# A change to a kernel

A Trainium2 kernel in raw Bass. Each change is traced through the code before it is run; then its result is given, and at the end why.

## The inputs

From the reference program:

~~~python
D_MODEL = 1024
BATCH = 1
SEQ = 512
DEPTH = 2
N_MIXERS = 2
PLE_DIM = 256
ATT_HEADS = 16
ATT_HEAD_DIM = 64
ATT_WIDTH = ATT_HEADS * ATT_HEAD_DIM
QUERY_BLOCK = 128
REC_HEADS = 8
REC_KEY_DIM = 128
REC_VAL_DIM = 128
REC_WIDTH = REC_HEADS * REC_KEY_DIM
REC_VWIDTH = REC_HEADS * REC_VAL_DIM
CHUNK = 64
N_ATT_LAYERS = (DEPTH + 1) // 2
N_REC_LAYERS = DEPTH // 2
EPS = 1e-6
DEPTH_2 = 1
HEAD_DIM = 64
N_HEADS_A = 8
N_HEADS_B = 8
WIDTH_A = N_HEADS_A * HEAD_DIM
WIDTH_B = N_HEADS_B * HEAD_DIM
ROPE_DIM = HEAD_DIM // 4
ROPE_THETA = 500000.0
IDX_HEADS = 8
IDX_DIM = 64
TOPK_MAX = 256
BLOCK_Q = 128
D_FF = 4 * D_MODEL
IN_SPLITS = (WIDTH_A, WIDTH_A, WIDTH_A,
             WIDTH_B, WIDTH_B, WIDTH_B,
             IDX_HEADS * IDX_DIM, IDX_DIM,
             IDX_HEADS,
             D_MODEL, D_MODEL)
IN_COLS = sum(IN_SPLITS)
_drawn_inputs = setup_inputs
def setup_inputs(seed=0):
    out = dict(first_inputs(seed))
    for name, value in second_inputs(seed + 1).items():
        if name != "x":
            out[name + "_2"] = value
    return out
def setup_inputs(seed=0):
    import zlib
    import numpy as np
    out = dict(_drawn_inputs(seed))
    spreads = {}
    factors = {'b_ada_2': 4.807, 'g_post_mix_2': 3.677, 'g_pre_ffn_2': 3.712, 'g_post_ffn_2': 3.82}
    for name, (base, spread) in spreads.items():
        noise = np.random.default_rng([zlib.crc32(name.encode()), seed]).standard_normal(out[name].shape)
        drawn = base * np.exp(spread * noise) if base else spread * noise
        out[name] = __import__('jax').numpy.asarray(drawn.astype(out[name].dtype))
    for name, factor in factors.items():
        out[name] = (out[name] * factor).astype(out[name].dtype)
    return out
~~~

## The kernel

This version passes the check below. Parts that the changes do not touch are left out, as marked.

~~~python
from contextlib import ExitStack
import numpy as np
import concourse.bass as bass
from concourse import mybir
P = 128
T = 512
TT = T // P
D = 1024
KT = D // P
G = 512
HD = 64
NEG = -3.0e38
# ... lines 13 to 21 left out
GATE_A = [3, 7, 0, 4, 1, 5, 2, 6]
GATE_B = [3, 7, 0, 4, 1, 5, 2, 6]
TREE = {4: 0, 8: 128, 16: 192, 32: 224, 64: 240, 128: 248}
KOFF = [0, 128, 384, 768]
REC_UNITS = [(0, 1), (2, 3), (4, 5), (6, 7), (8,), (9, 10), (11, 12), (13,)]
# ... lines 27 to 33 stand in the diff
I32 = mybir.dt.int32
ALU = mybir.AluOpType
ACT = mybir.ActivationFunctionType
AX = mybir.AxisListType
TV = "DDDDAADDADDAA"
# ... lines 39 to 44 left out
STAGES = [
    ("tv0", "AAAA", 2, 0, 0), ("v0", "AAAA", 2, 0, 0), ("fl0", "A", 0, 0, 0), ("q0", "A" * 8, 4, 0, 0), ("ka0", "AAAA", 2, 0, 0),
    ("kb0", "AAAAA", 2, 0, 0), ("ada_c", "A", 0, 0, 0), ("g0", "", 4, 0, 0),
# ... lines 48 to 70 left out
PRODUCTS = [("B11", "A11", 1), ("T1", "S1", 5), ("B22", "S4", 3), ("T3", "S3", 7), ("B21", "A12", 2), ("T2", "S2", 6), ("T4", "A22", 4)]
LAST_OF_K0, LAST_OF_K1 = 2 * 3 + 1, 2 * 4 + 1
def tiles_done(step):
    return (STK_AHEAD + sum(a + b for a, b in STK_DENSE[:step + 1])) // KT
def gate_bank(l, m):
# ... lines 76 to 81 stand in the diff
    def __init__(self, eng, sem):
        self.eng, self.sem, self.n = eng, sem, 0
    def mark(self, ins):
        self.n += 1
# ... lines 86 to 88 left out
    def after(self, ins):
        self.mark(ins)
        self.wait()
def build(nc, a):
    ctx = ExitStack()
    with ctx:
# ... lines 95 to 101 left out
        at = {x: slots_at + 4 * 4096 * j for j, x in enumerate("ABCD")}
        slot = {x: slots[:, 4096 * j:4096 * j + 4096] for j, x in enumerate("ABCD")}
        feat = {x: slot[x][:, :].rearrange("p (k t) -> p k t", k=KT) for x in "ABCD"}
        tok = {x: slot[x][:, :].rearrange("p (t d) -> p t d", t=TT) for x in "ABCD"}
# ... lines 106 to 125 left out
        grow = sb("gain_row", [P, D])
        mask_at = nc.sbuf_base
        mask = sb("causal_mask", [P, T])
        ident = sb("ident", [P, P])
# ... lines 130 to 159 left out
        tok_p = slot["C"][:, 0:1024].rearrange("p (t d) -> p t d", t=TT)
        junk = [slot["C"][:, 2048 + D * j:3072 + D * j] for j in range(2)]
        mod_rows = slot["C"][0:48, 1024:1152]
# ... lines 163 to 169 left out
        strict_neg = grow[:, 0:P]
        t_at = {1: at["C"], 2: at["C"] + 8192, 3: at["D"], 4: at["D"] + 8192}
# ... lines 172 to 186 left out
        def product_sum(j, m):
            if j in (2, 3):
                return tok["B"][:, m, (j - 2) * G:(j - 1) * G]
            if j in (4, 5):
                return tok["B"][:, 2 + m, (j - 4) * G:(j - 3) * G]
            return feat["A"][:, {1: 0, 6: 2, 7: 4}[j] + m, :]
        stk_att = [slot["A"][:, 1024 * (r + 1):1024 * (r + 2)].rearrange("p (e c) -> p e c", e=2) for r in range(3)]
        stk_home = [tok["C"][:, 2 * r:2 * r + 2, 0:G] for r in range(2)]
# ... lines 195 to 203 left out
        r_tree = wl[:, 0:4, :].rearrange("p a (b c) -> p (a b) c", b=2)
        r_kt = [wl[:, 4 + e, 0:384] for e in range(2)]
        r_st = [[wl[:, 4 + e, 384:512]] + [wl[:, 6, (2 * e + j) * P:(2 * e + j + 1) * P] for j in range(2)] for e in range(2)]
        r_junk = wl[:, 7, 0:2 * P]
# ... lines 208 to 214 stand in the diff
        ps = ctx.enter_context(nc.psum_tensor("banks", [P, 8, 512], F32))
        w_landed = [sem(f"w_landed{s}") for s in range(SLOTS)]
        w_split, w_ready, w_free = sem("w_split"), sem("w_ready"), sem("w_free")
        bank_full, free = sem("bank_full"), {"A": sem("free_act"), "D": sem("free_dve")}
# ... lines 219 to 222 left out
        S = {}
        def sg(name):
            if name not in S:
                S[name] = sem(name)
            return S[name]
# ... lines 228 to 265 left out
        for name, count in (("v0", 1), ("q0", 2), ("ka0", 1)):
# ... lines 267 to 269 left out
        by_tiles("g0")
# ... lines 271 to 305 left out
        def _(sp):
# ... lines 307 to 332 left out
            first = [2 * D, 2 * D + G, 0, G, D, D + G]
            for k in range(2):
                sp.dma_start(x_cols[:, k, :], a["c_x_cols"][k * P:k * P + P, :]).then_inc(sg(f"first_in{k}"), 16)
                s = slot_of() if k == 0 else 0
                sp.dma_start(raw[0][:, k, :], win0[k * P:k * P + P, first[0]:first[0] + G]).then_inc(sg(f"first_in{k}"), 16)
# ... lines 338 to 403 left out
        def _(pool):
# ... lines 405 to 463 left out
        def _(pe):
# ... lines 465 to 523 left out
            def groups(name, count, kinds, skip=0, **kw):
                n0, c0 = BASE[name][0] + 4 * skip, BASE[name][1] + 2 * skip
                for g in range(count):
                    group(n0 + 4 * g, c0 + 2 * g, kinds, **kw)
            def turn(n, t, src, ready):
                pe.wait_ge(*ready)
                for b in range(2):
                    wait_bank(n + b)
                    for k in range(4):
                        f = (4 * b + k) * P
                        tr = pe.transpose(bank(n + b)[:, k * P:k * P + P], src[:, t, f:f + P], ident[:, :])
                    tr.then_inc(bank_full, 1)
            def first_turns(name, ready):
                for t in range(2):
                    turn(BASE[name][0] + TV_T[t], t, tok["D"], (ready, t + 1))
            def norm_and_values(name, ready):
                n0, c, _, _ = BASE[name]
                def part(m, ch, k0=0, kn=4):
# ... lines 542 to 546 left out
                for ch in range(2):
                    for m in range(2):
# ... lines 549 to 553 left out
                        if (ch, m) == (1, 1):
                            part(1, 1, 0, 1)
                            turn(n0 + TV_T[2], 2, tok["D"], (ready, 3))
                            part(1, 1, 1, 3).then_inc(bank_full, 1)
                        elif ch == 1:
                            part(m, ch).then_inc(bank_full, 1)
                        else:
                            part(m, ch)
                turn(n0 + TV_T[3], 3, tok["D"], (ready, 4))
                for m in range(2, 4):
                    pe.wait_ge(*emptied(n0 + TV_T[m] + 1))
                    wait_bank(n0 + TV_V[m])
                    mm = part(m, 0)
                    if m == 3:
                        mm.then_inc(w_free, 1)
                    part(m, 1).then_inc(bank_full, 1)
            def beside(x, tile, k):
                c = BASE[x][1] + tile // 2
                cut = slice(tile % 2 * P, tile % 2 * P + P)
                if k == 0:
                    pe.wait_ge(sg(x + "_free"), tile + 1)
                    pe.wait_ge(w_ready, c - 1)
                w_h, w_l = beside_h[c % SLOTS][:, k, cut], beside_l[c % SLOTS][:, k, cut]
                pe.matmul(ps[:, 7, :], w_h, xh[:, k, :], start=k == 0, stop=False)
                pe.matmul(ps[:, 7, :], w_h, xl[:, k, :], start=False, stop=False)
                mm = pe.matmul(ps[:, 7, :], w_l, xh[:, k, :], start=False, stop=k == 7)
                if k == 7:
                    mm.then_inc(sg(x + "_full"), 1)
# ... lines 582 to 584 left out
            def attention_scores(x, bias, q_of, k_of, t):
                i, r = divmod(t, 3)
                if t >= 2:
                    pe.wait_ge(sg(x + "_max"), rows_of_steps(t - 2))
                for q, c in ATT_ROWS[r]:
                    kw = (q + 1) * P
                    banks = [ps[:, 2 * (t % 2) + e, c:c + kw] for e in range(2)]
                    for e in range(2):
                        hs = slice(HD * e, HD * e + HD)
                        mm = pe.matmul(banks[e], q_of(i)[hs, q * P:q * P + P], k_of(i)[hs, 0:kw], start=True, stop=not bias)
                        if not bias and (q, c) == ATT_ROWS[r][-1]:
                            mm.then_inc(sg(x + "_scores"), 1)
                    if bias:
                        for e in range(2):
                            hs = slice(HD * e, HD * e + HD)
                            mm = pe.matmul(banks[e], sel_neg[hs, 2 * i + e:2 * i + e + 1].broadcast_to([HD, P]), bias_k[hs, 0:kw],
# ... lines 601 to 607 stand in the diff
                def turns(t):
                    pe.wait_ge(sg(x + "_norm"), rows_of_steps(t))
                    for e in range(2):
                        for c in range(0, ATT_COLS[t % 3], P):
                            mm = pe.transpose(ps[:, 4 + e, c:c + P], probs[e][t % 3][:, c:c + P], ident[:, :])
                    mm.then_inc(sg(x + "_turned"), 1)
                def sums(t):
                    i, r = divmod(t, 3)
                    if r == 0 and i >= 1:
                        pe.wait_ge(sg(x + "_out"), i)
                    pe.wait_ge(sg(x + "_evac"), t + 1)
                    for q, c in ATT_ROWS[r]:
                        for j in range(q + 1):
                            for e in range(2):
                                mm = pe.matmul(ps[HD * e:HD * e + HD, 6, q * P:q * P + P], v_of(j, 2 * i + e),
                                               turned[:, e, c + j * P:c + j * P + P], start=j == 0, stop=j == q)
                    if r == 2:
                        mm.then_inc(sg(x + "_summed"), 1)
                def units(n):
# ... lines 627 to 635 stand in the diff
                    if t + 2 < steps:
                        scores(t + 2)
                    turns(t)
                    if ahead and t == steps - 1:
                        ahead()
                    units(dense[t + 1])
                sums(steps - 1)
# ... lines 643 to 661 left out
            def row_of_roots(ch, m):
                if ch == 0 and m == 0:
                    pe.wait_ge(const_in, 16)
                    pe.wait_ge(*emptied(n0))
                    for t in range(TT):
                        mm = pe.matmul(ps[:, 0, t * P:t * P + P], stat[:, 32 + t:33 + t].broadcast_to([P, P]), ident[:, :], start=True, stop=True)
                    mm.then_inc(sg("row_full"), 1)
            groups("v0", 1, False, between=row_of_roots)
# ... lines 670 to 695 left out
            picks = ident[:, :].rearrange("p (q r) -> p r q", q=4)
            for c in range(4):
                mm = pe.matmul(bank(n)[:, 8 * c:8 * c + 8], ada_rows[:, c * P:c * P + P], picks[:, 0:2, :], start=True, stop=True)
            mm.then_inc(bank_full, 1)
            of_fox = (lambda i: feat["A"][:, i, :]), (lambda i: feat["B"][:, i, :])
            def first_fox_scores():
                all_banks_free("outa0")
# ... lines 703 to 710 stand in the diff
                       between=last_pair_turned if l else None)
                if l == 0:
                    pe.wait_ge(sg("g0_free"), KT + 1)
                n = BASE[f"pt{l}"][0]
                pe.wait_ge(sg("p_in"), 16 * (l + 1))
                for k in range(2):
                    wait_bank(n + k)
                    for t in range(TT):
                        tr = pe.transpose(bank(n + k)[:, t * P:t * P + P], tok_p[:, t, k * P:k * P + P], ident[:, :])
                    tr.then_inc(bank_full, 1)
                if l == 1:
# ... lines 722 to 724 left out
                    pe.transpose(bank(n)[:, 0:P], small[:, 0:P], ident[:, :]).then_inc(bank_full, 1)
                groups(f"outb{l}", 1, False, act_h=yh, act_l=yl)
                n0, c0, _, _ = BASE[f"mid{l}"]
# ... lines 728 to 733 left out
                group_by_halves(BASE[f"pg{l}"][0] + 4, BASE[f"pg{l}"][1] + 2, xh, xl, last=gate_bank(l, 7),
                                ahead_of_last=lambda: first_turns(f"tv{l + 1}", sg(f"tv{l + 1}_xn")))
            def turn_output(i, e, b):
                pe.wait_ge(sg("rec_out"), 2 * i + (e + 1))
                for j in range(TT):
                    mm = pe.transpose(ps[:, b, j * P:j * P + P], tok["D"][:, j, (2 * i + e) * P:(2 * i + e + 1) * P], ident[:, :])
# ... lines 740 to 766 left out
            for i in range(4):
                q_, k_ = [feat["A"][:, 2 * i + e, :] for e in range(2)], [feat["C"][:, 2 * i + e, :] for e in range(2)]
                if i < 2:
                    pe.wait_ge(sg("f_ready"), 2 if i == 0 else KT)
                for s in range(8):
# ... lines 772 to 774 left out
                    for e in range(2):
# ... lines 776 to 782 left out
                        for j in range(TT):
                            for b in range(0, P, w if s < 6 else 2 * w):
                                ks, qs = j * P + b, j * P + b + (w if s > 5 else 0)
                                mm = pe.matmul(ps[b:b + w, e, j * w:j * w + w], k_[e][:, ks:ks + w], q_[e][:, qs:qs + w],
# ... lines 787 to 803 left out
                for e in range(2):
                    v0 = (2 * i + e) * P
# ... lines 806 to 810 left out
                for e in range(2):
                    v0 = (2 * i + e) * P
# ... lines 813 to 829 left out
            n, c, _, _ = BASE["qi2"]
# ... lines 831 to 849 left out
            n, c, _, _ = BASE["vb2"]
            for m in range(TT):
# ... lines 852 to 862 left out
                for q in range(1, TT):
                    kw = (q + 1) * P
# ... lines 865 to 904 left out
            def stick_output(t):
# ... lines 906 to 909 left out
                for q, c in STK_ROWS[r]:
                    for j in range(q + 1):
                        for e in range(2):
                            v0 = G + i * P + HD * e
# ... lines 914 to 917 left out
            dense = [0]
# ... lines 919 to 937 left out
            n0, c0, _, _ = BASE["merge2"]
# ... lines 939 to 948 left out
            n0, c, _, _ = BASE["norm3"]
# ... lines 950 to 974 left out
            n, c, _, _ = BASE["ffn"]
# ... lines 976 to 1008 left out
        def _(act):
            A = Chain(act, act_self)
            highs = [0]
            def high(c):
# ... lines 1013 to 1017 left out
                act.activation(wh[s][:, 0:kn, :], raw[s][:, 0:kn, :], ACT.Copy).then_inc(w_split, 1)
            def high_after(name, d=0):
                high(BASE[name][1] + d + 2)
            def empty(n, dst, func=ACT.Copy, **kw):
                act.wait_ge(bank_full, n + 1)
                act.activation(dst, ps[:, n % 8, :], func, **kw).then_inc(free["A"], 1)
# ... lines 1024 to 1027 left out
            def square(name, src, total, to=None):
# ... lines 1029 to 1032 left out
                act.activation(to, src, ACT.Square, scale=1.0 / 32.0, accum_out=total).then_inc(sg(name + "_squared"), 1)
                squares.append((sg(name + "_squared"), 1 + sum(x[0] is sg(name + "_squared") for x in squares)))
            def add_eps(name, x):
                act.wait_ge(*squares[-1])
                act.activation(x, x, ACT.Identity, bias=eps).then_inc(sg(name + "_eps"), 1)
            def root(name, dst, x, bias):
                act.wait_ge(*squares[-1])
                act.activation(dst, x, ACT.Sqrt, bias=bias).then_inc(sg(name + "_root"), 1)
# ... lines 1041 to 1043 left out
            def turned(name, n, t):
                for b in range(2):
                    act.wait_ge(bank_full, n + b + 1)
                    act.activation(xh[:, 4 * b:4 * b + 4, t * P:t * P + P], ps[:, (n + b) % 8, :].rearrange("p (k c) -> p k c", k=4),
                                   ACT.Copy).then_inc(sg(name + "_hi"), 1)
# ... lines 1049 to 1069 left out
            def out_and_ple(l):
                if l == 0:
                    act.wait_ge(sg("fox_out"), 8)
                act.dma_start(tok_p, a["p"][l, 0].rearrange("(t p) d -> p t d", p=P)).then_inc(sg("p_in"), 16)
                if l == 1:
                    act.wait_ge(sg("post0"), TT)
                    act.dma_start(grow[:, :], a["norm_post"][1].partition_broadcast(P)).then_inc(sg("gain_row_in"), 16)
# ... lines 1077 to 1083 left out
                for k in range(2):
                    act.wait_ge(bank_full, n + k + 1)
                    act.activation(p_h[:, k, :], ps[:, (n + k) % 8, :], ACT.Copy).then_inc(sg(f"pt{l}_hi"), 1)
                if l == 1:
                    n = BASE["modt"][0]
                    act.wait_ge(bank_full, n + 1)
                    act.activation(mod_rows, ps[0:48, n % 8, 0:P], ACT.Copy).then_inc(free["A"], 1)
# ... lines 1091 to 1107 left out
                if l == 0:
                    act.dma_start(g_row, a["norm_pre"][1].partition_broadcast(P)).then_inc(sg("rows_in"), 16)
                else:
                    act.wait_ge(sg("mod_out"), 16)
                    act.dma_start(g_row, mods.ap()[1].partition_broadcast(P)).then_inc(sg("rows_in"), 16)
                    act.dma_start(s_row, mods.ap()[0].partition_broadcast(P)).then_inc(sg("rows_in"), 16)
                    act.dma_start(wki, a["c_w_ki"].rearrange("p (k n) -> p k n", k=KT)).then_inc(const_in, 16)
                n0, _, u0, _ = BASE[f"pg{l}"]
                name = f"tv{l + 1}"
                def gate(m):
                    empty_to_ev(gate_bank(l, m), u0 + m, ACT.Sigmoid)
                def square_of_half(m):
                    half, t = divmod(m, 4)
# ... lines 1121 to 1123 left out
                high_after(f"pg{l}", 0)
                for m in range(8):
                    if m == 4:
                        high_after(f"pg{l}", 2)
                    if m == 7:
                        turned(name, BASE[name][0] + TV_T[0], 0)
                        turned(name, BASE[name][0] + TV_T[1], 1)
                        high_after(f"pg{l}", 3)
                    gate(m)
                    if m == 1:
                        high_after(f"pg{l}", 1)
# ... lines 1135 to 1143 left out
                norm_and_values(name, (lambda m: tok["D"][:, m, 0:G]) if l == 0 else (lambda m: tok["C"][:, m, 0:G]))
            def beside(x, tile, dst):
                act.wait_ge(sg(x + "_full"), tile + 1)
                act.activation(dst, ps[:, 7, :], ACT.Copy).then_inc(sg(x + "_free"), 1)
            def attention(x, pairs, side, dense, probs, turned, emptied, first_tile_early=False, ahead_of_last=None):
                steps = 3 * pairs
                def exps(t):
                    for e in range(2):
                        for q, c in ATT_ROWS[t % 3]:
                            x_, k = probs[e][t % 3][:, c:c + (q + 1) * P], 2 * q + e
                            exped[0] += 1
                            act.wait_ge(sg(x + "_max"), exped[0])
                            act.activation(x_, x_, ACT.Exp, scale=-1.0, bias=nmax[:, k:k + 1], accum_out=esum[:, k:k + 1])\
                               .then_inc(sg(x + "_exp"), 1)
                def gate_tiles(last):
                    for tile in range(moved[0], last):
                        if ahead_of_last and tile == KT - 1:
                            ahead_of_last()
                        emptied(tile)
                        if tile % 2:
                            high_after(side, tile // 2)
                    moved[0] = max(moved[0], last)
                exped, moved = [0], [0]
                exps(0)
                exps(1)
                for t in range(steps):
                    if t > 0:
                        gate_tiles(tiles_behind(dense, t - 1))
                    act.wait_ge(sg(x + "_turned"), t + 1)
                    w = ATT_COLS[t % 3]
                    act.activation(turned[:, :, 0:w], ps[:, 4:6, 0:w], ACT.Copy).then_inc(sg(x + "_evac"), 1)
                    if t == 0 and first_tile_early:
                        gate_tiles(tiles_behind(dense, 0))
                    if t + 2 < steps:
                        exps(t + 2)
                gate_tiles(KT)
                act.wait_ge(sg(side + "_free"), KT + 1)
            def gate_of_fox(tile):
                g, th = feat["A"][:, tile, :], feat["B"][:, tile, :]
                act.wait_ge(sg("g0_full"), tile + 1)
                act.activation(g, ps[:, 7, :], ACT.Copy, scale=0.5).then_inc(sg("g0_free"), 1)
                act.wait_ge(sg("g0_free"), tile + 2)
                act.activation(th, g, ACT.Tanh).then_inc(sg("g0_tanh"), 1)
# ... lines 1187 to 1189 left out
            for k in range(KT):
                act.wait_ge(sg(f"first_in{k if k < 2 else k // 2 + 1}"), 32 if k % 4 < 2 else 16)
                act.activation(xh[:, k, :], x_cols[:, k, :], ACT.Copy, scale=gain0[:, k:k + 1]).then_inc(sg("first_hi"), 1)
                if k % 4 == 2:
                    act.wait_ge(w_landed[k // 4], 16)
                act.activation(wh[k // 4][:, k % 4, :], raw[k // 4][:, k % 4, :], ACT.Copy).then_inc(sg("first_hi"), 1)
            highs[0] = 2
            act.dma_start(ident[:, :], a["c_ident"]).then_inc(const_in, 16)
            A.after(act.activation(stat[:, 40:48], c_col, ACT.Silu))
# ... lines 1199 to 1205 stand in the diff
            for m in range(TT):
                square("tv0", h[:, m, :], stat[:, 8 + m:9 + m], to=tok["A"][:, m, :])
                root("tv0", stat[:, 32 + m:33 + m], stat[:, 8 + m:9 + m], eps)
            high(3)
            act.wait_ge(sg("tv0_inv"), TT)
            for m in range(TT):
                empty(BASE["tv0"][0] + m, tok["C"][:, m, 0:G], scale=stat[:, 32 + m:33 + m])
            high_after("v0", 0)
            for m in range(TT):
                empty(BASE["v0"][0] + m, tok["C"][:, m, G:D], scale=stat[:, 32 + m:33 + m])
            high_after("v0", 1)
            n = BASE["fl0"][0]
            act.wait_ge(sg("fl_split"), 1)
            empty(n, feat["B"][:, 6, :], ACT.Identity, bias=bfc)
# ... lines 1220 to 1222 left out
            A.after(act.activation(feat["B"][:, 7, :], feat["B"][:, 7, :], ACT.Exp, scale=-1.0))
            act.activation(feat["B"][:, 7, :], feat["B"][:, 7, :], ACT.Ln, bias=1.0).then_inc(sg("fl_ln"), 1)
            act.preload_act_table_set("exp_and_others")
            empty_groups("q0", 2, lambda m: feat["A"][:, m, :], scale=HD ** -0.5)
            act.wait_ge(sg("fox_bias"), 1)
            empty_groups("ka0", 1, lambda m: feat["B"][:, m, :])
            high_after("kb0", 0)
            for m in range(4):
                empty(kb0_bank(m), feat["B"][:, 4 + m, :])
                if m == 1:
                    empty(ADA_ROWS, ada_rows)
                    act.sem_inc(sg("g0_free"), 1)
            n = BASE["ada_c"][0]
            act.wait_ge(bank_full, n + 1)
# ... lines 1237 to 1243 stand in the diff
            empty_groups("v1", 1, lambda m: tok["D"][:, m, G:D])
            n0, _, u0, _ = BASE["fq1"]
            for m in range(8):
                if m % 4 == 0:
                    high_after("fq1", m // 2)
                empty_to_ev(n0 + m, u0 + m, ACT.Sigmoid)
                if m % 4 == 3:
                    high_after("fq1", m // 2)
# ... lines 1252 to 1255 left out
            act.activation(ada_rows, ps[:, BASE["ada_l"][0] % 8, :], ACT.Copy).then_inc(sg("rows_moved"), 1)
# ... lines 1257 to 1260 left out
            def far(i, e, s):
                w = 1 << s - 1
                act.wait_ge(sg("lev_used"), 16 * i + (2 * s + e + 1))
                for b in range(0, P, 2 * w):
                    ins = act.activation(chunked(r_sc[e], slice(b, b + w), b + w, w), chunked(ps[:, e, 0:TT * w], slice(b, b + w), 0, w), ACT.Copy)
                ins.then_inc(sg("far_kept"), 1)
            act.wait_ge(sg("r_cleared"), 1)
            for i in range(4):
                beside("g1", 2 * i, gate1(2 * i))
                for e in range(2):
                    act.wait_ge(sg("lev_kept"), 12 * i + (e + 11))
                    for b in range(0, P, 32):
                        ins = act.activation(chunked(r_sc[e], slice(b, b + 32), b, 32), chunked(r_near[e], slice(b, b + 32), 0, 32), ACT.Copy)
# ... lines 1274 to 1277 left out
                for e in range(2):
                    act.wait_ge(sg("kd_turned"), 2 * i + (e + 1))
                    act.activation(r_kt[e], ps[:, 3 + e, 0:384], ACT.Copy).then_inc(sg("kd_copied"), 1)
                beside("g1", 2 * i + 1, gate1(2 * i + 1))
                high_after("g1", i)
                for e in range(2):
                    act.wait_ge(sg("rec_full"), 2 * i + (e + 3))
                    for j in range(TT):
                        act.activation(r_junk[:, (4 * e + j) % 2 * P:(4 * e + j) % 2 * P + P], ps[:, 3 + e, j * P:j * P + P],
                                       ACT.Square, accum_out=stat2[:, i * 8 + 4 * e + j:i * 8 + 4 * e + j + 1])\
# ... lines 1288 to 1290 left out
                act.activation(r, r, ACT.Sqrt, bias=eps, scale=1.0 / P).then_inc(sg("o_root"), 1)
# ... lines 1292 to 1295 left out
                for e in range(2):
                    for j in range(TT):
                        ins = act.activation(tok["D"][:, j, (2 * i + e) * P:(2 * i + e + 1) * P], ps[:, 3 + e, j * P:j * P + P],
                                             ACT.Copy, scale=stat2[:, i * 8 + 4 * e + j:i * 8 + 4 * e + j + 1])
# ... lines 1300 to 1304 left out
            def rope_out(g):
                for hh in range(2):
                    act.dma_start(rows_of_heads(straight, g, hh, 0, 16), feat["B"][HD * hh:HD * hh + 16, 4 * g:4 * g + 4, :])\
                       .then_inc(sg("rope_out"), 16)
                    for f in (0, 8):
                        act.dma_start(rows_of_heads(swapped, g, hh, f, 8), feat["B"][HD * hh + 8 - f:HD * hh + 16 - f, 4 * g:4 * g + 4, :])\
                           .then_inc(sg("rope_out"), 16)
            def rope_rows_back(g):
                act.wait_ge(sg("rope_out"), 96 * (g + 1))
                for j, x in enumerate((straight, swapped)):
# ... lines 1315 to 1318 left out
            def roped_back(g):
                act.wait_ge(sg("roped_out"), 16 * (g + 1))
                for hh in range(2):
                    act.dma_start(feat["B"][HD * hh:HD * hh + 16, 4 * g:4 * g + 4, :], rows_of_heads(turned_by_rope, g, hh, 0, 16))\
# ... lines 1323 to 1333 left out
            n, _, u, _ = BASE["qi2"]
# ... lines 1335 to 1342 left out
            for m in range(TT):
# ... lines 1344 to 1346 left out
                for j in range(6):
# ... lines 1348 to 1351 left out
                    kw = (j // 2 + 2) * P
                    act.activation(idx_r[b % 4][:, 0:kw], ps[:, (n + 7 * m + j + 1) % 8, 0:kw], ACT.Relu).then_inc(free["A"], 1)
# ... lines 1354 to 1403 left out
            for t in range(STK_STEPS):
# ... lines 1405 to 1412 left out
                act.activation(stk_turned[:, :, 0:w], ps[:, 4:6, 0:w], ACT.Copy).then_inc(sg("stk_moved"), 1)
# ... lines 1414 to 1423 left out
            n0, _, u0, _ = BASE["merge2"]
# ... lines 1425 to 1436 left out
            act.dma_start(grow[:, :], mods.ap()[2].partition_broadcast(P)).then_inc(sg("gain_row_in"), 16)
            act.dma_start(g_row3, mods.ap()[4].partition_broadcast(P)).then_inc(sg("rows_in"), 16)
            act.dma_start(s_row3, mods.ap()[3].partition_broadcast(P)).then_inc(sg("rows_in"), 16)
# ... lines 1440 to 1451 left out
            def high_by_tiles(k0):
# ... lines 1453 to 1456 left out
                for k in (k0, k0 + 1):
                    act.activation(wh[s][:, k, :], raw[s][:, k, :], ACT.Copy).then_inc(sg("n3_hi"), 1)
# ... lines 1459 to 1478 left out
            act.dma_start(grow[:, :], mods.ap()[5].partition_broadcast(P)).then_inc(sg("gain_row_in"), 16)
            n, c, u, _ = BASE["norm3"]
# ... lines 1481 to 1484 left out
            n, c, u, _ = BASE["ffn"]
            def high_of_t(j, made):
                act.wait_ge(sg("t_made"), made)
                act.activation(t_high[j][:, :, :], t_raw[j][:, :, :], ACT.Copy).then_inc(w_split, 1)
            def high_of_first_columns(c):
# ... lines 1490 to 1493 left out
                act.activation(by_k_h[s][:, :, 0, :], by_k_r[s][:, :, 0, :], ACT.Copy).then_inc(w_split, 1)
            def high_of_y(i):
                act.wait_ge(sg("sums_made"), i + 1)
                left, right, sums = y_parts(0)
                act.activation(sums, y_parts(2)[2], ACT.Copy).then_inc(sg("y_hi"), 1)
                act.activation(right, ev[:, 2:4, :], ACT.Copy).then_inc(sg("y_hi"), 1)
                act.activation(left, ev[:, 0:2, 0:2 * P], ACT.Copy).then_inc(sg("y_hi"), 1)
            for i in range(1, 9):
                if i < 8:
# ... lines 1503 to 1512 left out
                    if i == 7:
                        for m in range(4):
                            act.wait_ge(sg("last_squared"), m + 1)
                            act.activation(xh[:, m, :], ev[:, m, :], ACT.Copy).then_inc(sg("last_hi"), 1)
# ... lines 1517 to 1530 left out
        def _(dve):
# ... lines 1532 to 1561 left out
                V.mark(dve.tensor_tensor(tok["D"][:, t, cut], h[:, t, cut], g[:, cut], ALU.mult))
# ... lines 1563 to 1570 left out
            def first_half(l):
                n = BASE[f"outa{l}"][0]
                dve.wait_ge(sg("gain_row_in"), 16 * (l + 1))
                for m in range(TT):
                    dve.wait_ge(sg(f"outa{l}_squared"), m + 1)
                    dve.tensor_tensor(tok["B"][:, m, 0:G], ps[:, (n + m) % 8, :], grow[:, 0:G], ALU.mult).then_inc(free["D"], 1)
            def gain_of_second_half(l, m):
# ... lines 1578 to 1582 left out
                dve.reciprocal(stat[:, 12 + m:13 + m], stat[:, 12 + m:13 + m]).then_inc(free["D"], 1)
# ... lines 1584 to 1590 left out
            def out_and_ple(l):
# ... lines 1592 to 1595 left out
                    dve.tensor_tensor(p_l[:, k, :], ps[:, (n + k) % 8, :], p_h[:, k, :].bitcast(F32), ALU.subtract).then_inc(free["D"], 1)
# ... lines 1597 to 1600 left out
                n0, _, u0, _ = BASE[f"pg{l}"]
# ... lines 1602 to 1651 left out
            def attention(x, pairs, strip, probs, output, ahead, gate=None, split=None):
                steps = 3 * pairs
                def maxima(t):
                    for e in range(2):
                        dve.wait_ge(sg(x + "_scores"), 2 * t + (e + 1))
                        for q, c in ATT_ROWS[t % 3]:
                            kw, k = (q + 1) * P, 2 * q + e
                            dve.tensor_tensor_reduce(probs[e][t % 3][:, c:c + kw], ps[:, 2 * (t % 2) + e, c:c + kw], strip(q), -1.0,
                                                     -NEG, ALU.add, ALU.min, nmax[:, k:k + 1]).then_inc(sg(x + "_max"), 1)
                def normalised(t):
                    ks = [2 * q + e for q, _ in ATT_ROWS[t % 3] for e in range(2)]
                    a, b = min(ks), max(ks) + 1
                    dve.wait_ge(sg(x + "_exp"), rows_of_steps(t))
                    V.after(dve.reciprocal(rsum[:, a:b], esum[:, a:b]))
                    for q, c in ATT_ROWS[t % 3]:
                        for e in range(2):
                            x_, k = probs[e][t % 3][:, c:c + (q + 1) * P], 2 * q + e
                            dve.tensor_scalar(x_, x_, rsum[:, k:k + 1], None, ALU.mult).then_inc(sg(x + "_norm"), 1)
                maxima(0)
                ahead(0)
                normalised(0)
                maxima(1)
                ahead(1)
                normalised(1)
                ahead(2)
                for t in range(steps):
                    if t + 2 < steps:
                        maxima(t + 2)
                    done = t // 3 - 1 if t % 3 == 0 and t > 0 else None
                    if done is not None:
                        if gate:
                            gate(done)
                        output(done)
                    if 0 < t < steps - 1:
                        normalised(t + 1)
                    if split and done is not None:
                        split(done)
                if gate:
                    gate(pairs - 1)
                ahead(3)
                output(pairs - 1)
                if split:
                    split(pairs - 1)
            def gated_output_of_fox(i):
                g, w = feat["A"][:, i, :], feat["B"][:, i, :]
                dve.wait_ge(sg("fox_summed"), i + 1)
                V.after(dve.tensor_tensor(w, ps[:, 6, :], g, ALU.mult))
                dve.sem_inc(sg("fox_out"), 1)
            def gate_of_fox(i):
                g, w = feat["A"][:, i, :], feat["B"][:, i, :]
                dve.wait_ge(sg("g0_tanh"), i + 1)
                V.after(dve.scalar_tensor_tensor(out=g, in0=w, scalar=1.0, in1=g, op0=ALU.add, op1=ALU.mult))
            def split_of_fox(i):
                w = feat["B"][:, i, :]
                V.after(dve.tensor_copy(yh[:, i, :], w))
                dve.tensor_tensor(yl[:, i, :], w, yh[:, i, :].bitcast(F32), ALU.subtract).then_inc(sg("fox_split"), 1)
# ... lines 1708 to 1711 left out
            def modulation(first, last):
                for n in range(first, last):
# ... lines 1714 to 1727 left out
            def modulation_columns(first, last, sums):
                V.after(dve.tensor_tensor(modc[:, first:last], modc[:, first:last], sums, ALU.add))
# ... lines 1730 to 1755 left out
            for m in range(TT):
                dve.wait_ge(sg("tv0_root"), m + 1)
                dve.reciprocal(stat[:, 32 + m:33 + m], stat[:, 32 + m:33 + m]).then_inc(sg("tv0_inv"), 1)
# ... lines 1759 to 1772 left out
            for m in range(TT):
                x, x_h, x_l = (y[:, 4:8, m * P:m * P + P] for y in (x_cols, xh, xl))
                dve.wait_ge(bank_full, BASE["v0"][0] + m + 1)
                V.after(dve.tensor_copy(x_h, x))
                dve.tensor_tensor(x_l, x, x_h.bitcast(F32), ALU.subtract).then_inc(sg("x_lo"), 1)
            dve.wait_ge(sg("x_lo"), 16)
            V.after(dve.tensor_copy(lbc[:, 0:2, :], lb_in))
            V.after(dve.tensor_tensor(lbc[:, 2, :], lbc[:, 0, :], lbc[:, 1, :], ALU.max))
            dve.tensor_tensor(lbc[:, 3, :], lbc[:, 0, :], lbc[:, 2, :], ALU.subtract)
# ... lines 1782 to 1789 stand in the diff
            V.after(dve.reciprocal(lbc[:, 1, :], lbc[:, 0, :]))
            V.after(dve.tensor_tensor(lbc[:, 3, :], lbc[:, 3, :], lbc[:, 1, :], ALU.mult))
            V.after(dve.tensor_tensor(lbc[:, 4, :], lbc[:, 4, :], lbc[:, 1, :], ALU.mult))
            V.after(dve.tensor_tensor(lbc[:, 1, :], lbc[:, 3, :], lbc[:, 4, :], ALU.add))
            V.after(dve.tensor_tensor(lbc[:, 1, :], lbc[:, 1, :], lbc[:, 3, :], ALU.subtract))
# ... lines 1795 to 1799 left out
            n0, _, u0, _ = BASE["fq1"]
            for m in range(8):
# ... lines 1802 to 1804 left out
                V.after(dve.tensor_scalar(feat["C"][:, m, :], e, lbc[:, 5, m:m + 1], lbc[:, 0, m:m + 1], ALU.mult, ALU.add))
# ... lines 1806 to 1819 left out
            dve.sem_inc(free["D"], 1)
# ... lines 1821 to 1823 left out
            def invert(i):
                dve.wait_ge(sg("o_root"), i + 1)
                dve.reciprocal(stat2[:, 8 * i:8 * i + 8], stat2[:, 8 * i:8 * i + 8]).then_inc(sg("o_inverse"), 1)
# ... lines 1827 to 1836 left out
            for i in range(4):
                q_, k_ = [feat["A"][:, 2 * i + e, :] for e in range(2)], [feat["C"][:, 2 * i + e, :] for e in range(2)]
# ... lines 1839 to 1899 left out
            n, _, u, _ = BASE["qi2"]
            ki_sin, turned = feat["A"][:, 4, :], ps[:, (n + 9) % 8, :].rearrange("p (t c) -> p t c", t=TT)
# ... lines 1902 to 1905 left out
            dve.sem_inc(free["D"], 3)
            V.after(dve.tensor_tensor(ki_raw, ki_raw, ki_sin, ALU.add))
            dve.sem_inc(sg("roped"), 1)
            def index_sums(m):
                for j in range(6):
                    b, q, hh = 6 * m + j, j // 2 + 1, 2 * m + j % 2
                    kw = (q + 1) * P
# ... lines 1913 to 1925 left out
            def choose(q, first=0, last=TOPK // 8):
                kw = (q + 1) * P
# ... lines 1928 to 1999 left out
                        dve.tensor_copy(feat["D"][:, 3 + 4 * j, :], ev[:, j, :]).then_inc(sg("gb2_moved"), 1)
            stick_split(3)
            n0, _, u0, s0 = BASE["merge2"]
# ... lines 2003 to 2011 left out
                        V.after(dve.tensor_tensor(e, e, feat["D"][:, GATE_B[k], :], ALU.mult))
# ... lines 2013 to 2064 left out
            n, c, u, _ = BASE["ffn"]
# ... lines 2066 to 2100 left out
                        dve.sem_inc(free["D"], 1)
# ... lines 2102 to 2117 left out
                dve.tensor_tensor(y, y, ps[:, (n + m) % 8, :], ALU.add).then_inc(free["D"], 1)
            dve.wait_ge(sg("gain_row_in"), 64)
            for t in range(TT):
                dve.wait_ge(*emptied(n + t))
                V.after(dve.tensor_tensor(tok["D"][:, t, 0:G], tok["B"][:, t, 0:G], grow[:, 0:G], ALU.mult))
# ... lines 2123 to 2126 left out
                dve.tensor_tensor(y, y, ps[:, (n + m) % 8, :], ALU.add).then_inc(free["D"], 1)
                dve.wait_ge(*emptied(n + m))
                V.mark(dve.tensor_tensor(tok["D"][:, t, G:D], y, grow[:, G:D], ALU.mult))
            def last_rows(t, c0, c1):
                dve.scalar_tensor_tensor(out=h[:, t, c0:c1], in0=tok["D"][:, t, c0:c1], scalar=stat[:, 12 + t:13 + t], in1=h[:, t, c0:c1],
                                         op0=ALU.mult, op1=ALU.add).then_inc(sg("final"), 1)
# ... lines 2133 to 2204 left out
~~~

## The check

Each version is built for the chip and then run in the instruction-level simulator with its race detector on. The run must end, and the outputs must be finite and agree with the reference within bounds. A version can fail by a data race, a semaphore race, a deadlock, NaN or inf, wrong values, a read of memory that it has not written, or a refusal by the build. The simulator fills memory that was never written with NaN and refuses most reads of bytes that still belong to an earlier tile.

## Change 1, to the kernel above

~~~diff
--- before.py
+++ after.py
@@ -27,7 +27,9 @@
 ATT_ROWS = [[(1, 0), (0, 256)], [(2, 0)], [(3, 0)]]
 ATT_COLS = [384, 384, 512]
 ATT_COUNT = [4, 6, 8]
-FOX_DENSE = [5, 3] + 5 * [3, 2, 3] + 8 * [2]
+FOX_AHEAD = 5
+FOX_DENSE = [(2, 1), (2, 2), (2, 2), (5, 3), (5, 3), (2, 2), (2, 2), (5, 3)] + 4 * [(2, 2)]
+FOX_TWOS = len(FOX_DENSE)
 TOP_DENSE = [5, 3] + 3 * [4, 4, 8] + [4, 4]
 F32 = mybir.dt.float32
 F32R = mybir.dt.float32r
@@ -76,6 +78,12 @@
     return BASE[f"tv{l + 1}"][0] + TV_G if m == 7 else BASE[f"pg{l}"][0] + m
 def rows_of_steps(t):
     return 8 * (t // 3) + ATT_COUNT[t % 3]
+def fox_tiles_done(d):
+    return (FOX_AHEAD + sum(a + b for a, b in FOX_DENSE[:d])) // KT
+def fox_summed_at(d):
+    return [] if d == 0 else list(range(*((2 * d - 3, 2 * d), (2 * d - 2, 2 * d), (2 * d - 2, 2 * d - 1))[d % 3]))
+def fox_pairs_done(d):
+    return [t // 3 for t in fox_summed_at(d) if t % 3 == 2]
 def tiles_behind(dense, t):
     return sum(dense[:t + 2]) // KT
 class Chain:
@@ -208,7 +216,7 @@
         r_near = [wl[:, 7, (2 + e) * P:(3 + e) * P] for e in range(2)]
         bias_k = nc.alloc_sbuf_tensor_at("bias_k", [P, T], F32R, offset=at["D"] + 2048 * 4)
         fox_s = [[ev[:, e, :], ev[:, 2 + e, :], feat["D"][:, 5 + e, :]] for e in range(2)]
-        fox_p = feat["D"][:, 0:2, :]
+        fox_p = [feat["D"][:, 0:2, :], feat["D"][:, 2:4, :], grow[:, :].rearrange("p (e t) -> p e t", e=2)]
         top_s = [[ev[:, e, :], ev[:, 2 + e, :], wl[:, 4 + e, :]] for e in range(2)]
         top_p = wk[:, 4:6, :]
         nmax, esum, rsum = stat[:, 16:24], stat[:, 48:56], stat[:, 56:64]
@@ -601,7 +609,7 @@
                                            start=False, stop=True)
                             if (q, c) == ATT_ROWS[r][-1]:
                                 mm.then_inc(sg(x + "_scores"), 1)
-            def attention(x, pairs, bias, side, dense, probs, turned, q_of, k_of, v_of, begin, ahead=None, first_units=0):
+            def attention(x, pairs, bias, side, dense, probs, turned, q_of, k_of, v_of, begin, ahead=None):
                 steps, unit = 3 * pairs, [0]
                 def scores(t):
                     attention_scores(x, bias, q_of, k_of, t)
@@ -627,9 +635,8 @@
                     for _ in range(n):
                         beside(side, *divmod(unit[0], KT))
                         unit[0] += 1
-                units(first_units)
                 begin()
-                units(dense[0] - first_units)
+                units(dense[0])
                 for t in range(steps):
                     if t > 0:
                         sums(t - 1)
@@ -703,8 +710,45 @@
                 pe.wait_ge(sg("fox_bias"), 1)
                 attention_scores("fox", True, *of_fox, 0)
                 attention_scores("fox", True, *of_fox, 1)
-            attention("fox", 8, True, "g0", FOX_DENSE, fox_s, fox_p, *of_fox,
-                      lambda j, hd: tok["C"][:, j, HD * hd:HD * hd + HD], begin=first_fox_scores, first_units=1)
+            def fox_turns(t):
+                pe.wait_ge(sg("fox_norm"), rows_of_steps(t))
+                for e in range(2):
+                    for c in range(0, ATT_COLS[t % 3], P):
+                        mm = pe.transpose(ps[:, 4 + e, c:c + P], fox_s[e][t % 3][:, c:c + P], ident[:, :])
+                mm.then_inc(sg("fox_turned"), 1)
+            def fox_sums(t):
+                i, r = divmod(t, 3)
+                if r == 0 and i >= 1:
+                    pe.wait_ge(sg("fox_out"), i)
+                pe.wait_ge(sg("fox_evac"), t + 1)
+                for q, c in ATT_ROWS[r]:
+                    for j in range(q + 1):
+                        for e in range(2):
+                            v0 = HD * (2 * i + e)
+                            mm = pe.matmul(ps[HD * e:HD * e + HD, 6, q * P:q * P + P], tok["C"][:, j, v0:v0 + HD],
+                                           fox_p[t % 3][:, e, c + j * P:c + j * P + P], start=j == 0, stop=j == q)
+                if r == 2:
+                    mm.then_inc(sg("fox_summed"), 1)
+            fox_unit = [0]
+            def fox_beside(units):
+                for _ in range(units):
+                    beside("g0", *divmod(fox_unit[0], KT))
+                    fox_unit[0] += 1
+            fox_beside(1)
+            first_fox_scores()
+            fox_beside(FOX_AHEAD - 1)
+            for d, (between_turns, after_turns) in enumerate(FOX_DENSE):
+                for t in fox_summed_at(d):
+                    fox_sums(t)
+                if d + 1 < FOX_TWOS:
+                    attention_scores("fox", True, *of_fox, 2 * d + 2)
+                    attention_scores("fox", True, *of_fox, 2 * d + 3)
+                fox_turns(2 * d)
+                fox_beside(between_turns)
+                fox_turns(2 * d + 1)
+                fox_beside(after_turns)
+            for t in fox_summed_at(FOX_TWOS):
+                fox_sums(t)
             def out_and_ple(l):
                 groups(f"outa{l}", 1, False, act_h=yh, act_l=yl, ready=(sg("rec_split" if l else "fox_split"), 0),
                        tile_ready=None if l else lambda m: (sg("fox_out"), 8 if m == 3 else 7),
@@ -1199,7 +1243,6 @@
             act.sem_inc(sg("c_silu"), 1)
             act.dma_start(wfl, a["c_w_fl"].rearrange("p (k n) -> p k n", k=KT)).then_inc(sg("fl_in"), 16)
             act.dma_start(mask[:, :], a["c_mask"]).then_inc(late_in, 16)
-            act.dma_start(grow[:, :], a["norm_post"][0].partition_broadcast(P)).then_inc(sg("gain_row_in"), 16)
             act.preload_act_table_set("sqrt_and_others")
             high(2)
             act.wait_ge(sg("x_in"), 16)
@@ -1237,7 +1280,37 @@
             act.activation(msum.rearrange("p (i c) -> p c i", c=4), ps[:, n % 8, 0:32].rearrange("p (c i) -> p c i", c=4), ACT.Copy)\
                .then_inc(free["A"], 1)
             high_after("kb0", 1)
-            attention("fox", 8, "g0", FOX_DENSE, fox_s, fox_p, gate_of_fox)
+            def fox_exps(t):
+                for e in range(2):
+                    for j, (q, c) in enumerate(ATT_ROWS[t % 3]):
+                        x, k = fox_s[e][t % 3][:, c:c + (q + 1) * P], 2 * q + e
+                        act.wait_ge(sg("fox_max"), rows_of_steps(t) - (2 - e) * len(ATT_ROWS[t % 3]) + j + 1)
+                        act.activation(x, x, ACT.Exp, scale=-1.0, bias=nmax[:, k:k + 1], accum_out=esum[:, k:k + 1])\
+                           .then_inc(sg("fox_exp"), 1)
+            def fox_evacuated(t):
+                w = ATT_COLS[t % 3]
+                act.wait_ge(sg("fox_turned"), t + 1)
+                act.activation(fox_p[t % 3][:, :, 0:w], ps[:, 4:6, 0:w], ACT.Copy).then_inc(sg("fox_evac"), 1)
+            def gates_of_fox(first, last):
+                for tile in range(first, last):
+                    gate_of_fox(tile)
+                    if tile % 2:
+                        high_after("g0", tile // 2)
+            fox_exps(0)
+            fox_exps(1)
+            for d in range(FOX_TWOS):
+                if d > 0:
+                    gates_of_fox(fox_tiles_done(d - 1), fox_tiles_done(d))
+                if d + 1 < FOX_TWOS:
+                    fox_exps(2 * d + 2)
+                fox_evacuated(2 * d)
+                if d + 1 < FOX_TWOS:
+                    fox_exps(2 * d + 3)
+                fox_evacuated(2 * d + 1)
+            gates_of_fox(fox_tiles_done(FOX_TWOS - 1), KT)
+            act.wait_ge(sg("g0_free"), KT + 1)
+            act.wait_ge(sg("fox_summed"), 8)
+            act.dma_start(grow[:, :], a["norm_post"][0].partition_broadcast(P)).then_inc(sg("gain_row_in"), 16)
             act.wait_ge(sg("lb_sub"), 1)
             act.activation(lbc[:, 3:5, :], lbc[:, 3:5, :], ACT.Exp).then_inc(sg("lb_exp"), 1)
             out_and_ple(0)
@@ -1782,8 +1855,43 @@
             dve.tensor_tensor(lbc[:, 4, :], lbc[:, 1, :], lbc[:, 2, :], ALU.subtract).then_inc(sg("lb_sub"), 1)
             modulation(0, 8)
             dve.wait_ge(late_in, 16)
-            attention("fox", 8, lambda q: mask[:, 384 - q * P:512], fox_s, gated_output_of_fox, lambda part: None,
-                      gate=gate_of_fox, split=split_of_fox)
+            def fox_maxima(t):
+                for e in range(2):
+                    dve.wait_ge(sg("fox_scores"), 2 * t + (e + 1))
+                    for q, c in ATT_ROWS[t % 3]:
+                        kw, k = (q + 1) * P, 2 * q + e
+                        dve.tensor_tensor_reduce(fox_s[e][t % 3][:, c:c + kw], ps[:, 2 * (t % 2) + e, c:c + kw], mask[:, 384 - q * P:512], -1.0,
+                                                 -NEG, ALU.add, ALU.min, nmax[:, k:k + 1]).then_inc(sg("fox_max"), 1)
+            def fox_normalised(t):
+                ks = [2 * q + e for q, _ in ATT_ROWS[t % 3] for e in range(2)]
+                a, b = min(ks), max(ks) + 1
+                dve.wait_ge(sg("fox_exp"), rows_of_steps(t))
+                V.after(dve.reciprocal(rsum[:, a:b], esum[:, a:b]))
+                for q, c in ATT_ROWS[t % 3]:
+                    for e in range(2):
+                        x, k = fox_s[e][t % 3][:, c:c + (q + 1) * P], 2 * q + e
+                        dve.tensor_scalar(x, x, rsum[:, k:k + 1], None, ALU.mult).then_inc(sg("fox_norm"), 1)
+            fox_maxima(0)
+            fox_maxima(1)
+            fox_normalised(0)
+            fox_normalised(1)
+            for d in range(FOX_TWOS):
+                if d + 1 < FOX_TWOS:
+                    fox_maxima(2 * d + 2)
+                for i in fox_pairs_done(d):
+                    gate_of_fox(i)
+                    gated_output_of_fox(i)
+                if d + 1 < FOX_TWOS:
+                    dve.wait_ge(sg("fox_turned"), 2 * d + 1)
+                    fox_maxima(2 * d + 3)
+                    fox_normalised(2 * d + 2)
+                    fox_normalised(2 * d + 3)
+                for i in fox_pairs_done(d):
+                    split_of_fox(i)
+            for i in fox_pairs_done(FOX_TWOS):
+                gate_of_fox(i)
+                gated_output_of_fox(i)
+                split_of_fox(i)
             out_and_ple(0)
             dve.wait_ge(sg("lb_exp"), 1)
             V.after(dve.tensor_tensor(lbc[:, 0, :], lbc[:, 3, :], lbc[:, 4, :], ALU.add))
~~~

### Trace

1. The hunks, in order.
   - Constants: FOX_DENSE becomes 12 pairs of unit counts, and FOX_AHEAD = 5 is new.
   - Helpers: `fox_tiles_done`, `fox_summed_at`, `fox_pairs_done`.
   - `fox_p` becomes three buffers: rows 0:2 and 2:4 of feat["D"], and `grow`.
   - The PE `attention` loses `first_units`.
   - PE fox code: `fox_turns` (banks 4, 5), `fox_sums` (bank 6), `fox_beside` (bank 7), in double steps.
   - ACT: the load of `grow` moves behind the attention. `fox_exps`, `fox_evacuated` and `gates_of_fox` are new.
   - DVE: `fox_maxima`, `fox_normalised`, and a loop with a wait on `fox_turned`.

2. Counts. The FOX_DENSE pairs sum to 3, 4, 4, 8, 8, 4, 4, 8, then four times 4, which is 59. With 5 ahead that is 64 = 8 * 8 units. `fox_tiles_done(d)` for d = 0..12 gives 0, 1, 1, 2, 3, 4, 4, 5, 6, 6, 7, 7, 8. `fox_summed_at` gives [], [0,1], [2], [3,4,5], [6,7], [8], and at d = 12 [21,22,23]. Each of the 24 steps is summed once.

3. Does the order of gates and pairs deadlock? Pair 0 is summed at d = 2, and DVE needs `g0_tanh` 1. ACT makes tile 0 at its d = 1, after PE finished 8 units in d = 0. Pair 1 is summed at d = 3, and its tile 1 is made at ACT d = 3. Pair 5 is summed at d = 9, and tile 5 is made at d = 8. Pair 7 follows the loop, and `gates_of_fox(7, 8)` supplies it. `fox_sums(3)` waits for `fox_out` 1, which DVE gives in its d = 2 while PE is past the sums of d = 2. No cycle appears.

4. Does the new DVE wait block? At d = 0 it wants `fox_turned` 1. PE reaches `fox_turns(0)` after scores 2 and 3, which need `fox_max` 4 and 6. Both come from the prologue's maxima 0 and 1. `fox_turns(0)` needs `fox_norm` 4, also from the prologue. The wait is met.

5. Probability slots. `fox_maxima(2d+3)` rewrites slot 2d % 3, which `fox_turns(2d)` reads. The wait `fox_turned >= 2d + 1` closes that. `fox_maxima(2d+2)` rewrites the slot of step 2d-1. It waits for scores 2d+2, issued on PE behind `fox_turns(2d-1)`, and the Trainium skill's TensorE page says matmuls start and complete in program order. That closes too.

6. `fox_p[t % 3]`. ACT writes buffer 0 for step 3 after `fox_turned` 4. PE issues turns 3 in d = 1, behind sums 0. For step 5, turns 5 follow sums 2 in d = 2. For step 6, turns 6 follow sums 3 in d = 3. Each rewrite is behind its last reader. `grow` is reloaded only after `fox_summed` 8, so the last sums have read it.

7. Score banks. `attention_scores(t)` writes 2*(t%2)+e and waits for `rows_of_steps(t - 2)` of `fox_max`. Scores 2 wait for 4, scores 3 for 6, and scores 6 for 14. The DVE reader of each bank is finished first.

8. Banks 4 and 5: is the previous step's evacuation finished before the next transposes write them? The writer is `pe.transpose(ps[:, 4 + e, c:c + P], ...)`. The reader is `act.activation(fox_p[t % 3][:, :, 0:w], ps[:, 4:6, 0:w], ACT.Copy)`. There is a single pair of banks for every t. The general form kept this safe because `sums(t - 1)`, with its wait on evac t, came before `turns(t)`.

9. By hand at d = 0. `fox_summed_at(0)` is empty, so PE runs no `fox_sums` and no wait on `fox_evac`. It issues scores 2 and 3, then `fox_turns(0)` with its increment to `fox_turned` 1. Next come two units of `fox_beside`, which are k = 5 and 6 of tile 0. `beside` waits only at k == 0. Then `fox_turns(1)` waits for `fox_norm` 6 and writes banks 4 and 5 again, columns 0:384.

10. Could `fox_norm` 6 imply evacuation 0? It comes from the prologue's `fox_normalised(1)`, which waits for `fox_exp` 6. Those exps are ACT's `fox_exps(0)` and `fox_exps(1)`, issued before the loop. ACT then runs `fox_exps(2)` and only afterwards `fox_evacuated(0)`. So `fox_norm` 6 can be reached with evacuation 0 not even begun. No other wait stands on PE between the two turns.

11. Middle trip, d = 4. `fox_turns(9)` waits for norm of step 9, which needs `fox_exps(9)`, issued at ACT's d = 3 between `fox_evacuated(6)` and `fox_evacuated(7)`. It must follow evacuation 8, and nothing says so. The beside units in between can start a tile and wait on `g0_free`, but those gates precede evacuation 8 on ACT. At d = 11 the two units give the same result for step 23 against evacuation 22. The gap recurs in every double step.

12. Across double steps at d = 2: `fox_turns(4)` needs evacuation 3, but sums 2 waits only for `fox_evac` 3, which is evacuation 2. Norm of step 4 rests on `fox_exps(4)`, issued before evacuation 3. This too is open.

13. The consequence. TensorE writes and ScalarE reads the same banks, partitions and columns with no order. The Trainium skill's PSUM page says a TensorE write and a ScalarE read on one bank and quadrant collide and raise an error. An overwritten step 0 would also give wrong values, but the unordered pair is met first by the detector, already at d = 0.

14. Weighing. Counts, gates, score banks and buffers close, and the printed lines show no build fault in the views of feat["D"] and `grow`; their dtype lines are left out. The forecast is a data race between `fox_turns(1)` and `fox_evacuated(0)` on PSUM banks 4 and 5, with no semaphore chain to close it on any schedule.

Verdict before the run: it fails with a data race (chance of passing: 6 in 100).

### Result

The version failed with a data race.

~~~text
PsumBankConflict: PSUM bank conflict (core 0): Activation READ(banks) and the earlier PE WRITE(banks) both use PSUM bank 4, partitions 0-31, and nothing orders them: the earlier instruction is PE instruction #670 and engine Activation is only synchronized with PE instructions through #661.
Prior Instruction I-1781 :  PE Matmult out=[dt.float32@banks_set+2304:[[4096, 128], [1, 128]]] in=[dt.float32@ident_set:[[128, 128], [1, 128]], dt.float32@ev_set+1280:[[2048, 128], [1, 128]]] start_tensor_calc=True stop_tensor_calc=True is_transpose=True tile_size=(128, 128) tile_position=(0, 0) 
Current Instruction I-9750 : ACT Activation wait:S[fox_turned]>=1 out=[dt.float32@slots_set+12288:[[16384, 128], [512, 2], [1, 384]]] in=[dt.float32@banks_set+2048:[[4096, 128], [512, 2], [1, 384]], 0, 1, 0] func=ActivationFunctionType.Copy  update:S[fox_evac]++1
~~~

## Trying a fix

Steps 8 to 10 found it: I-1781, PE #670, is a `fox_turns(1)` transpose into bank 4. I-9750 is `fox_evacuated(0)`, synchronised with PE only through #661. Step 12 adds double-step edges. Every `fox_turns(t)` after the first must wait for `fox_evac` t.

~~~diff
--- before.py
+++ after.py
@@ -713,4 +713,6 @@
             def fox_turns(t):
                 pe.wait_ge(sg("fox_norm"), rows_of_steps(t))
+                if t > 0:
+                    pe.wait_ge(sg("fox_evac"), t)
                 for e in range(2):
                     for c in range(0, ATT_COLS[t % 3], P):
~~~

Count t means evacuations 0 to t-1 have finished, so banks 4 and 5 are free before each rewrite. Evacuation 2d needs only turns 2d and exps 2d+2, whose scores PE issues earlier; tiles started between the turns need gates that ACT makes before that evacuation. No cycle follows. The remaining risk is a hidden clash of the new buffers in feat["D"] or `grow` with left-out lines. Chance of passing: 85 in 100.

The patched version passed the check.

The run confirms that the wait closes the race and brings no deadlock or second fault; it was not run on a chip. The patch cures the fault and gives up the unsafe overlap of turns t with copy t - 1. "Every `fox_turns(t)` after the first must wait" is too wide: turns 2, 6, 8, 12, 14, 18 and 20 were already ordered through `fox_evac` in `fox_sums`.

## Why change 1 failed

The rule is the one the Trainium skill's PSUM page gives: accesses of two engines to one bank and quadrant must be ordered.

Before the change, `sums(t - 1)` waited for `fox_evac` t in front of `turns(t)`. The regrouping puts two turns into one double step with no sums between them.

A chip could be harmed: where the two accesses overlap in time, the PSUM page says such a collision ends with status 1004 and colliding reads mostly return wrong data. PE could also overwrite a step before it is copied.

The trace in hindsight. The forecast was right. Steps 9 and 10 decided it, and both hold.

Recounted: 43 + 16 = 59 units, 64 with the five ahead; the summed steps; scores 6 waiting for 8 + 6 = 14; `fox_exps(9)` at d = 3.

Steps 11 and 12 name further places of the same gap, not run separately. The even turns are open only where `fox_summed_at(d)` stops at 2d - 2, at d = 2, 5, 8 and 11; the second turn of each double step is open throughout. The added wait covers them all from t = 1.

The patched version's pass supports the closures in steps 3 to 7. The dtype lines that step 14 had to leave open caused no fault: the program was built and ran.

To carry over. When a step loop is regrouped so that two producers of one PSUM bank pair run back to back, check that a wait, or a chain of waits, still orders the consumer's evacuation before the next producer; here that order had come only through `sums(t - 1)` before `turns(t)`.
